# A change to a kernel

A Trainium2 kernel in raw Bass. Each change is traced through the code before it is run; then its result is given, and at the end why.

## The inputs

From the reference program:

~~~python
D_MODEL = 1024
BATCH = 1
SEQ = 512
DEPTH = 2
CTX_LEN = 256
GRID_W = 64
HEAD_DIM = 64
D_MIX = D_MODEL
GROUP_W = D_MIX // 4
Q_BLOCK = 128
ROPE_THETA = 10000.0
NORM_EPS = 1e-6
D_FF = 2816
MLA_HEADS = 4
MLA_Q_RANK = 256
MLA_KV_RANK = 128
MLA_NOPE = 64
MLA_ROPE = 32
MLA_V = 64
RWKV_HEADS = 4
RWKV_N = 64
RWKV_W_LORA = 32
RWKV_A_LORA = 32
RWKV_G_LORA = 64
RWKV_LNX_EPS = 64e-5
NA_HEADS = 4
NA_WIN_R = 8
NA_WIN_C = 16
GQA_Q_HEADS = 4
GQA_KV_HEADS = 2
MLA_COLS = MLA_Q_RANK + MLA_KV_RANK + MLA_ROPE
RWKV_COLS = 3 * GROUP_W + 2 * RWKV_W_LORA + 2 * RWKV_A_LORA + RWKV_G_LORA
NA_COLS = 3 * GROUP_W
GQA_COLS = (GQA_Q_HEADS + 2 * GQA_KV_HEADS) * HEAD_DIM
N_IN_COLS = MLA_COLS + RWKV_COLS + NA_COLS + GQA_COLS
MIX_SPLITS = [MLA_COLS, MLA_COLS + RWKV_COLS, MLA_COLS + RWKV_COLS + NA_COLS]
kernel_name = 'hybrid_parallel_group_diffusion_trunk'
~~~

The reference program's inputs, by name, type and shape:

~~~text
x: float32 [1, 512, 1024]
c: float32 [1, 1024]
ctx: float32 [1, 256, 1024]
c_ctx: float32 [1024]
w_mod: float32 [2, 1024, 9216]
b_mod: float32 [2, 9216]
norm_ffn1: float32 [2, 1024]
ffn1_w_gu: float32 [2, 1024, 5632]
ffn1_w_down: float32 [2, 2816, 1024]
norm_mix: float32 [2, 1024]
w_in: float32 [2, 1024, 2656]
w_out: float32 [2, 1024, 1024]
mla_q_norm: float32 [2, 256]
mla_kv_norm: float32 [2, 128]
mla_w_uq: float32 [2, 256, 384]
mla_w_ukv: float32 [2, 128, 512]
mla_qn: float32 [2, 96]
mla_kn: float32 [2, 96]
rwkv_shift: float32 [2, 2, 960]
rwkv_w0: float32 [2, 2, 256]
rwkv_w2: float32 [2, 2, 32, 256]
rwkv_a0: float32 [2, 2, 256]
rwkv_a2: float32 [2, 2, 32, 256]
rwkv_g2: float32 [2, 64, 256]
rwkv_k_k: float32 [2, 256]
rwkv_k_a: float32 [2, 256]
rwkv_r_k: float32 [2, 4, 64]
rwkv_lnx_g: float32 [2, 256]
rwkv_lnx_b: float32 [2, 256]
na_qn: float32 [2, 64]
na_kn: float32 [2, 64]
na_rpb: float32 [2, 4, 15, 31]
gqa_qn: float32 [2, 64]
gqa_kn: float32 [2, 64]
norm_ffn2: float32 [2, 1024]
ffn2_w_gu: float32 [2, 1024, 5632]
ffn2_w_down: float32 [2, 2816, 1024]
~~~

## The kernel

This version passes the check below. Parts that the changes do not touch are left out, as marked.

~~~python
from contextlib import ExitStack
import numpy as np
import concourse.bass as bass
from concourse import mybir
F32 = mybir.dt.float32
F32R = mybir.dt.float32r
ACT = mybir.ActivationFunctionType
ALU = mybir.AluOpType
AXX = mybir.AxisListType.X
P = 128
D_MODEL, SEQ, CTX, DEPTH, D_FF = 1024, 512, 256, 2, 2816
GRID_W, GRID_R, HEAD = 64, 8, 64
KD = D_MODEL // P
NT = SEQ + CTX
# ... lines 15 to 18 left out
NFH = NF // 2
NTT = NT // P
# ... lines 21 to 24 left out
CH = 64
NCH = NT // CH
G_DECAY = float(np.exp(-0.5))
# ... lines 28 to 40 left out
CONSTS = ["ident", "ones", "ones64", "center64", "rot_g", "rot_m", "ident2", "sel_sums", "spread_a", "spread_b", "spread_c"]
class Signal:
    def __init__(self, sem, first=0):
        self.sem, self.base = sem, first
    def at(self, n):
        return self.base + n
    def phase_end(self, n):
        self.base += n
def build_trunk(nc, A):
    with ExitStack() as ctx:
# ... lines 51 to 53 left out
        R_G = R_N + 2 * KD * NTP * 4
        R_W = R_G + 2 * NFH * NT * 4
        R_T = R_W + 6 * NFH * P * 4
        arena_size = nc.sbuf_usable_end - start
        ctx.enter_context(nc.sbuf_tensor("arena", [P, (arena_size - 64) // 4], F32))
        place = {"T": R_T}
        def at(name, shape, off, dt=F32):
            return nc.alloc_sbuf_tensor_at(name, shape, dt, offset=off)
        def tmp(name, shape, dt=F32):
            n = 4 * int(np.prod(shape[1:]))
            t = at(name, shape, place["T"], dt)
            place["T"] += (n + 31) // 32 * 32
            assert place["T"] <= start + arena_size, (name, place["T"])
            return t
        TOK = NT * 4
# ... lines 69 to 85 left out
        K_ = {n: const[:, i, :] for i, n in enumerate(CONSTS)}
# ... lines 87 to 90 left out
        small = tmp("small", [P, 16])
# ... lines 92 to 107 left out
        ps = ctx.enter_context(nc.psum_tensor("ps", [P, 8, 512], F32))
# ... lines 109 to 119 left out
        def sem(name, first=0):
            return Signal(ctx.enter_context(nc.semaphore(name)), first)
# ... lines 122 to 147 left out
        EPS, LN_Q64, LN_Q96, EPS_KK, EPS_LNX, FOLD, LN_HALF, HALF_COL, HEAD_INV, HEAD_EPS, HEAD_LNC = 0, 1, 2, 3, 4, 5, 7, 8, 9, 10, 11
# ... lines 149 to 277 left out
                    act.dma_start(small[:, :], A["small"]).then_inc(setup_loaded.sem, 16)
# ... lines 279 to 802 left out
        mix_loaded = sem("mix_loaded")
# ... lines 804 to 812 left out
        def qkv(l):
# ... lines 814 to 816 left out
            slots = [psf[:, 1024 * i:1024 * i + NT] for i in range(3)]
# ... lines 818 to 822 left out
            spans = ((0, 512), (512, NT))
# ... lines 824 to 849 left out
            with nc.Block() as block:
# ... lines 851 to 857 left out
                def _(act):
# ... lines 859 to 876 left out
                    def rstds(rows, last, n):
                        act.wait_ge(hsq_summed.sem, sums_until(last))
                        act.activation(head_ln[rows, :], sq_sums[rows, :], ACT.Ln, bias=small[rows, HEAD_EPS:HEAD_EPS + 1],
                                       scale=small[rows, HEAD_INV:HEAD_INV + 1]).then_inc(head_ln_done.sem, 1)
# ... lines 881 to 891 left out
                    act.activation(head_ln[:, :], slots[U_KV_SUM % 3], ACT.Ln, bias=small[:, EPS:EPS + 1],
                                   scale=1.0 / P).then_inc(slot_freed[U_KV_SUM % 3].sem, 1)
# ... lines 894 to 924 left out
                def _(pe):
# ... lines 926 to 937 left out
                    def turn(b):
                        j, x0, x1 = turns[b]
                        out = fill(U_TURN[b])
                        for x in range(x0, x1):
                            mm = pe.transpose(out[:, (x - x0) * P:(x - x0 + 1) * P], value_cols(j, x), K_["ident"])
                        mm.then_inc(v_turned.sem, 1)
# ... lines 944 to 1124 left out
        def attention(l, nt):
# ... lines 1126 to 1176 left out
            with nc.Block() as block:
                @block.tensor
                def _(pe):
                    def scores(n):
                        emptied = n - 1 if n >= 1 and one_bank(n) and one_bank(n - 1) else n
                        spans = range(len(qk(n, 0)[1]))
# ... lines 1183 to 1192 left out
                    def turn(n, i):
                        pe.wait_ge(exp_ready[i].sem, exp_ready[i].at(n + 1))
                        for c, kts in enumerate(key_tiles(n)):
                            if 2 * n + i >= 1:
                                pe.wait_ge(probs_t_ready[c].sem, probs_t_ready[c].at(2 * n + i))
                            for x, kt in enumerate(kts):
                                mm = pe.transpose(ps[:, 4 + c, x * P:(x + 1) * P], probs[:, buf(n, i), kt * P:(kt + 1) * P],
                                                  K_["ident"])
                            mm.then_inc(probs_turned[c].sem, 1)
# ... lines 1202 to 1240 left out
                def _(act):
                    def exps(n, i):
# ... lines 1243 to 1245 left out
                        if scaled_by_act(n):
                            act.activation(stats[:, b:b + 1], stats[:, 12 + b:13 + b], ACT.Copy,
                                           scale=head_rstd[:, qt, stat:stat + 1]).then_inc(max_scaled.sem, 1)
# ... lines 1249 to 1253 left out
                        act.activation(probs[:, b, 0:nk], ps_s(n, i), ACT.Exp, bias=stats[:, b:b + 1],
                                       scale=head_rstd[:, qt, stat:stat + 1],
# ... lines 1256 to 1384 left out
        N_MASK = 11
        masks = tmp("masks", [P, 2, N_MASK, CH])
# ... lines 1387 to 1394 left out
        UNITS = 2 * NTT
        x_inv = at("x_inv", [P, UNITS, CH], R_G)
        xt_inv = at("xt_inv", [P, UNITS, CH], R_G + 2 * TOK)
        ar = at("ar", [P, 3, NT], R_G + 12 * TOK)
        bk = at("bk", [P, 2, NT], R_G + 15 * TOK)
        bk_end = at("bk_end", [P, 2, NT], R_G + 17 * TOK)
        a_mv = at("a_mv", [P, UNITS, P], R_G + 19 * TOK)
        b_nat = at("b_nat", [P, NTT, P], R_G + 21 * TOK)
        r_eff = at("r_eff", [P, NT], R_G)
        y_loc = at("y_loc", [P, NT], R_G + TOK)
        trans = at("trans", [P, NCH, CH], R_G + 2 * TOK)
        s_add = at("s_add", [P, NCH, CH], R_G + 3 * TOK)
# ... lines 1407 to 1415 stand in the diff
        v_step = sem("vector_step")
        a_step = sem("scalar_step")
        tanh_done, kk_raw = sem("tanh_done"), sem("kk_raw")
        sums_ready, rsq_ready = sem("head_sums_ready"), sem("head_rsqrt_ready")
        lora_ready, gate_tanh, exps_in, exps_out = sem("lora_ready"), sem("gate_tanh"), sem("exp_args"), sem("exp_done")
        gate_parts, decay_summed = sem("gate_parts"), sem("decay_summed")
        lora_loaded, scan_loaded = sem("lora_loaded"), sem("scan_loaded")
        features, features_end, rest_ready = sem("features"), sem("features_to_end"), sem("rest_ready")
# ... lines 1424 to 1430 stand in the diff
        state_ready, state_mm, y_ready, round_done = (sem("state_ready"), sem("state_product"), sem("y_ready"),
                                                      sem("round_done"))
        fin_ps, fin_v, fin_a = sem("final_products"), sem("final_vector"), sem("final_scalar")
        def rwkv(l, nt, following):
            ROUNDS = [(hp, d) for hp in range(2) for d in range(2)]
            SEGS = (LAT, CTXT)
            K_OF, R_OF, V_OF = U_RW + 2, U_RW, U_RW + 4
            slots = [psf[:, i * 1024:i * 1024 + NT] for i in range(4)]
            GROUPS, LEVELS = 3, 6
            UG = UNITS // GROUPS
# ... lines 1441 to 1447 stand in the diff
            def sum_decays(dve, r):
                dve.wait_ge(gate_parts.sem, gate_parts.at(3 * r + 1))
                if r >= 1:
                    dve.wait_ge(exps_out.sem, exps_out.at(5 * r))
                dve.tensor_tensor_scan(f[3][:, :], scan_ones[:, :], f[2][:, :], 0.0, ALU.mult,
                                       ALU.add).then_inc(decay_summed.sem, 1)
            def feature_products(eng, link, r):
                hp, d = ROUNDS[r]
                rho = ar[:, 1 + r % 2, :]
                c3 = lambda x: x[:, :].rearrange("p (a b) -> p a b", b=CH)
                eng.wait_ge(decay_summed.sem, decay_summed.at(r + 1))
# ... lines 1459 to 1483 left out
            def first_features(dve, link):
# ... lines 1485 to 1497 left out
                link(dve.tensor_tensor(f[1][:, :], f[1][:, :], u[:, K_OF, :], ALU.mult))
                dve.wait_ge(rsq_ready.sem, rsq_ready.at(1))
                dve.tensor_tensor(kk_n[:, 0, :], kk_n[:, 0, :], y_sum[0][:, :], ALU.mult).then_inc(kk_raw.sem, 1)
                dve.wait_ge(exps_out.sem, exps_out.at(2))
                dve.tensor_tensor(rho, rho, u[:, R_OF, :], ALU.mult)
                dve.wait_ge(kk_raw.sem, kk_raw.at(3))
                dve.wait_ge(exps_in.sem, exps_in.at(1))
                link(dve.tensor_tensor(f[2][:, :], f[0][:, :], kk_n[:, 0, :], ALU.mult))
                dve.wait_ge(exps_out.sem, exps_out.at(3))
                dve.tensor_tensor(ar[:, 0, :], ar[:, 0, :], kk_n[:, 0, :], ALU.mult)
                link(dve.tensor_tensor(bk[:, 1, :], bk[:, 0, :], f[1][:, :], ALU.mult))
# ... lines 1509 to 1525 stand in the diff
                @block.sync
                def _(sp):
                    sp.dma_start(lora[:, :], A["lora"][l]).then_inc(lora_loaded.sem, 16)
                    sp.dma_start(scan_ones[:, :], A["scan"]).then_inc(scan_loaded.sem, 16)
                    sp.dma_start(masks[:, :, :, :], A["masks"]).then_inc(mix_loaded.sem, 16)
# ... lines 1531 to 1533 left out
                def _(act):
                    own = [0]
                    def link(ins):
                        own[0] += 1
                        ins.then_inc(a_step.sem, 1)
                        act.wait_ge(a_step.sem, a_step.at(own[0]))
                    act.activation(u[0:64, U_WA, :], u[0:64, U_WA, :], ACT.Tanh).then_inc(tanh_done.sem, 1)
                    act.activation(u[0:64, U_GD, :], u[0:64, U_GD, :], ACT.Tanh, scale=0.5).then_inc(tanh_done.sem, 1)
                    def copy_mv(r):
# ... lines 1543 to 1548 stand in the diff
                            act.wait_ge(lora_ready.sem, lora_ready.at(2 * r + i + 1))
# ... lines 1550 to 1563 stand in the diff
                    def key_norm(hp):
# ... lines 1565 to 1588 stand in the diff
                                src = src.rearrange("p (a b) -> p a b", b=64)
                            else:
# ... lines 1591 to 1612 stand in the diff
                        act.wait_ge(chunk_ready.sem, chunk_ready.at(2 * r + 2))
                        act.activation(chunked(y_loc), by_chunk(0), ACT.Copy).then_inc(yloc_copied.sem, 1)
                        for i in range(NCH - 1):
                            act.wait_ge(state_mm.sem, state_mm.at(r * (NCH - 1) + i + 1))
                            act.activation(state[:, (i + 1) % 2, :], ps[:, 2 + i % 2, 0:CH], ACT.Copy).then_inc(state_ready.sem, 1)
                        if r + 1 < len(ROUNDS):
                            copy_natural(r + 1)
                    act.preload_act_table_set("natural_log_exp_and_others")
                    for hp in range(2):
                        act.wait_ge(fin_ps.sem, fin_ps.at(3 + hp))
                        act.activation(f[2 + hp][:, :], slots[1 - hp], ACT.Square).then_inc(fin_a.sem, 1)
                    for hp in range(2):
                        act.wait_ge(fin_ps.sem, fin_ps.at(5 + 2 * hp))
                        link(act.activation(f[2 + hp][:, :], slots[1 - hp], ACT.Ln, bias=small[:, EPS_LNX:EPS_LNX + 1],
                                            scale=1.0 / HEAD))
                        act.activation(f[2 + hp][:, :], f[2 + hp][:, :], ACT.Exp, scale=-0.5).then_inc(fin_a.sem, 1)
                @block.tensor
                def _(pe):
                    def low_rank(r):
                        hp, d = ROUNDS[r]
                        for i in range(2):
                            q = slice(64 * i + 32 * d, 64 * i + 32 * d + 32)
                            for a, e in spans:
                                mm = pe.matmul(slots[i][:, a:e], lora[q, hp * P:(hp + 1) * P], u[q, U_WA, a:e],
                                               start=True, stop=True)
# ... lines 1638 to 1647 stand in the diff
                        for tt in range(NTT):
                            t = slice(tt * P, (tt + 1) * P)
                            mm = pe.transpose(turn_slot(i)[:, t], src[:, t], K_["ident"])
                        mm.then_inc(nat_turned.sem, 1)
                    def score_tile(r, tt):
                        if tt == 0:
                            pe.wait_ge(features.sem, features.at(r + 1))
# ... lines 1655 to 1659 left out
                        for i in range(2):
                            for j, b in ((0, 0), (1, 1), (0, 1), (1, 0)):
                                c = slice(tt * P + b * CH, tt * P + (b + 1) * CH)
                                mm = pe.matmul(ps[hr(b), score_bank(tt) + j, i * P:(i + 1) * P], bk[hr(j), i, c],
                                               ar[hr(j), 0:2 + r % 2:1 + r % 2, c], start=True, stop=True)
# ... lines 1665 to 1667 left out
                    low_rank(0)
                    for hp in range(2):
                        pe.wait_ge(kk_squared.sem, kk_squared.at(hp + 1))
                        for a, e in spans:
                            mm = pe.matmul(slots[2 + hp][:, a:e], K_["ones64"], y_sum[hp][:, a:e], start=True, stop=True)
                        mm.then_inc(sums_ready.sem, 1)
                    pe.wait_ge(rsq_ready.sem, rsq_ready.at(2))
# ... lines 1675 to 1733 stand in the diff
                                               a_mv[hr(b), n, :], start=True, stop=True)
                            if n % UG == UG - 1:
                                mm.then_inc(w_ready.sem, 1)
                        pe.wait_ge(w_copied.sem, w_copied.at(GROUPS * (r + 1)))
                        for c in range(NCH):
                            tt, b = c // 2, c % 2
                            cc = slice(tt * CH, (tt + 1) * CH)
                            for j in range(2):
                                n = 2 * tt + j
                                pe.matmul(ps[hr(j), 2 + b, cc], neg_w[hr(b), n, 0:64], b_nat[hr(b), tt, hr(j)],
# ... lines 1744 to 1806 left out
                def _(dve):
                    own = [0]
                    def link(ins):
                        own[0] += 1
                        ins.then_inc(v_step.sem, 1)
                        dve.wait_ge(v_step.sem, v_step.at(own[0]))
# ... lines 1813 to 1821 left out
                    dve.tensor_scalar(u[0:64, U_GD, :], u[0:64, U_GD, :], 0.5, 0.5, ALU.mult,
                                      ALU.add).then_inc(tanh_done.sem, 1)
                    dve.wait_ge(scan_loaded.sem, scan_loaded.at(16))
                    first_features(dve, link)
                    dve.wait_ge(mix_loaded.sem, mix_loaded.at(16))
                    def mask_scores(r):
                        d = ROUNDS[r][1]
                        for tt in range(NTT):
                            bank = score_bank(tt)
                            dve.wait_ge(wkv_scores.sem, wkv_scores.at(r * NTT + tt + 1))
                            dve.tensor_tensor(sc[:, 2 * tt:2 * tt + 2, :, :].rearrange("p n a b -> p n (a b)"),
# ... lines 1833 to 1872 stand in the diff
                            dve.wait_ge(features.sem, features.at(r + 1))
                            for k in range(2):
                                dve.scalar_tensor_tensor(out=f[4 + k][:, :], in0=u[:, R_OF + k, :], scalar=col("rk", k),
                                                         in1=kd_sum[k][:, :], op0=ALU.mult, op1=ALU.mult).then_inc(fin_v.sem, 1)
                        dve.wait_ge(w_ready.sem, w_ready.at(GROUPS * (r + 1)))
                        i2 = K_["ident2"][:, 0:CH].rearrange("p (a b) -> p a b", a=1).broadcast_to([P, NCH, CH])
                        cd = chunk_decay[:, r % 2, :].rearrange("p (a b) -> p a b", b=1).broadcast_to([P, NCH, CH])
                        dve.wait_ge(exps_out.sem, exps_out.at(5 * r + 5))
                        link(dve.tensor_tensor(trans[:, :, :], i2, cd, ALU.mult))
                        dve.wait_ge(chunk_ready.sem, chunk_ready.at(2 * r + 1))
                        dve.tensor_tensor(trans[:, :, :].rearrange("p (t b) c -> p t b c", b=2), by_chunk(2),
                                          trans[:, :, :].rearrange("p (t b) c -> p t b c", b=2),
                                          ALU.add).then_inc(trans_ready.sem, 1)
                        dve.wait_ge(chunk_ready.sem, chunk_ready.at(2 * r + 2))
# ... lines 1887 to 1901 stand in the diff
                    def bonus(hp):
                        dve.wait_ge(fin_ps.sem, fin_ps.at(1 + hp))
                        dve.tensor_tensor(f[4 + hp][:, :], slots[2 + hp], u[:, V_OF + hp, :], ALU.mult).then_inc(fin_v.sem, 1)
# ... lines 1905 to 1908 left out
                    for hp in range(2):
# ... lines 1910 to 1916 left out
                        dve.tensor_tensor(mix[:, 2 + hp, :], f[hp][:, :], slots[2 + hp], ALU.mult).then_inc(fin_v.sem, 1)
                    own_v[0] = own[0]
                @block.gpsimd
                def _(pool):
                    own = [0]
                    def link(ins):
                        own[0] += 1
                        ins.then_inc(p_step.sem, 1)
                        pool.wait_ge(p_step.sem, p_step.at(own[0]))
# ... lines 1926 to 1942 stand in the diff
                x.phase_end(n)
        own_v, own_p = [0], [0]
# ... lines 1945 to 1951 left out
        for l in range(DEPTH):
            last = l == DEPTH - 1
# ... lines 1954 to 1976 left out
def layout(x, c, ctx, c_ctx, w_mod, b_mod, norm_ffn1, ffn1_w_gu, ffn1_w_down, norm_mix, w_in, w_out,
# ... lines 1978 to 1985 left out
    A = {}
    xt = np.concatenate([x[0], ctx[0]], 0)
# ... lines 1988 to 2037 left out
def constants():
    f = np.float32
    eye = np.eye(P, dtype=f)
# ... lines 2041 to 2043 left out
        at = offset
# ... lines 2045 to 2068 left out
    A = {"consts": np.ascontiguousarray(np.stack([mats[n] for n in CONSTS], 1))}
    small = np.zeros((P, 16), f)
    small[:, 0:5] = np.array([1e-6, np.log(HEAD ** -0.5), np.log(MLA_D ** -0.5), 1e-12, 64e-5])
    small[[0, 32, 64, 96], 5] = 1
    small[[1, 33, 65, 97], 6] = 1
# ... lines 2074 to 2099 left out
    M = []
    for d in range(2):
        before = (i[:, None] < i[None, :]) if d == 0 else (i[:, None] > i[None, :])
# ... lines 2103 to 2110 left out
    A["masks"] = np.ascontiguousarray(np.tile(np.stack(M).astype(f).transpose(2, 0, 1, 3), (2, 1, 1, 1)))
    return A
def kernel(**inputs):
# ... lines 2114 to 2117 left out
    A = {n: nc.dram_tensor(n, a.shape, mybir.dt.from_np(a.dtype), kind="ExternalInput").ap()
         for n, a in arrays.items()}
    A["yT"] = nc.dram_tensor("yT", (P, KD, SEQ), F32, kind="ExternalOutput").ap()
# ... lines 2121 to 2124 left out
~~~

## The check

Each version is built for the chip and then run in the instruction-level simulator with its race detector on. The run must end, and the outputs must be finite and agree with the reference within bounds. A version can fail by a data race, a semaphore race, a deadlock, NaN or inf, wrong values, a read of memory that it has not written, or a refusal by the build. The simulator fills memory that was never written with NaN and refuses most reads of bytes that still belong to an earlier tile.

## Change 1, to the kernel above

~~~diff
--- before.py
+++ after.py
@@ -1407,9 +1407,11 @@
         sc = at("sc", [P, UNITS, 4, CH], R_W)
         lx = at("lx", [P, UNITS, CH], R_W + 8 * TOK)
         neg_w = at("neg_w", [P, UNITS, P], R_W + 8 * TOK)
+        step_lo = [at(f"step_lo{i}", [P, UNITS, CH], R_W + k * TOK) for i, k in enumerate((8, 4, 5, 6, 7))]
         v_rw = at("v_rw", [P, NTT, P], R_W + 10 * TOK)
         f = [at(f"f{i}", [P, NT], R_N + (KD + k) * TOK) for i, k in enumerate((0, 1, 4, 5, 6, 7))]
         f.append(tmp("f6", [P, NT]))
+        step_lo.append(tmp("step_lo5", [P, UNITS, CH]))
         y_sum = [at(f"y_sum{i}", [P, NT], R_N + (2 + i) * TOK) for i in range(2)]
         kd_sum = [at(f"kd_sum{i}", [P, NT], R_N + (KD + 2 + i) * TOK) for i in range(2)]
         p_step = sem("pool_step")
@@ -1424,7 +1426,8 @@
         halves_ready, kk_squared = sem("halves_ready"), sem("kk_squared")
         nat_turned, nat_copied = sem("nat_turned"), sem("nat_copied")
         wkv_scores, wkv_masked = sem("wkv_scores"), sem("wkv_masked")
-        lx_ready, lx_masked, step_ready, x_ready = sem("lx_ready"), sem("lx_masked"), sem("inv_step"), sem("x_ready")
+        lx_ready, t_ready, step_ready = sem("lx_ready"), sem("t_ready"), sem("inv_step")
+        x_ready, xt_ready, lo_masked = sem("x_ready"), sem("xt_ready"), sem("step_blocks_masked")
         mv_ready, mv_copied, w_ready, w_copied = sem("mv_ready"), sem("mv_copied"), sem("w_ready"), sem("w_copied")
         chunk_ready, reff_ready, yloc_copied, trans_ready, sadd_copied = (
             sem("chunk_products"), sem("r_eff_ready"), sem("y_loc_copied"), sem("trans_ready"), sem("s_add_copied"))
@@ -1441,7 +1444,10 @@
             CTX_CH = list(range(SEQ // CH, NCH))
             LAT_CH = list(range(SEQ // CH))
             ORDER = [CTX_CH + LAT_CH, CTX_CH[::-1] + LAT_CH[::-1]]
+            STEPS = GROUPS * (LEVELS - 1)
+            MASK_OPS = GROUPS * LEVELS
             hr = lambda j: slice(64 * j, 64 * j + 64)
+            of_group = lambda g: slice(g * UG, (g + 1) * UG)
             by_chunk = lambda bank: ps[:, bank:bank + 2, 0:NTT * CH].rearrange("p b (t c) -> p t b c", c=CH)
             chunked = lambda x: x.rearrange("p (t b c) -> p t b c", b=2, c=CH)
             spans = ((0, 512), (512, NT))
@@ -1509,17 +1515,38 @@
                 dve.tensor_tensor(bk[:, 0, :], bk[:, 0, :], f[2][:, :], ALU.mult).then_inc(features.sem, 1)
                 dve.wait_ge(rsq_ready.sem, rsq_ready.at(2))
                 dve.tensor_tensor(kk_n[:, 1, :], kk_n[:, 1, :], y_sum[1][:, :], ALU.mult).then_inc(kk_raw.sem, 1)
+            def step_blocks(pool, r, li, g):
+                d = ROUNDS[r][1]
+                mask = masks[:, d, 5:6, :] if li == 0 else masks[:, 1 - d, 5 + li:6 + li, :]
+                pool.wait_ge(wkv_masked.sem, wkv_masked.at(r * NTT + 2 * g + 2))
+                pool.tensor_tensor(step_lo[li][:, of_group(g), :], sc[:, of_group(g), 0, :], mask.broadcast_to([P, UG, CH]),
+                                   ALU.mult).then_inc(lo_masked.sem, 1)
             def first_ends(pool, link):
                 c3 = lambda x: x[:, :].rearrange("p (a b) -> p a b", b=CH)
                 total = f[3][:, CH - 1::CH].rearrange("p (a b) -> p a b", b=1).broadcast_to([P, NCH, CH])
                 pool.wait_ge(features.sem, features.at(1))
                 pool.tensor_tensor(c3(f[5]), total, c3(f[3]), ALU.subtract).then_inc(rest_ready.sem, 1)
                 link(pool.tensor_copy(kd_sum[0][:, :], f[1][:, :]))
+                step_blocks(pool, 0, 0, 0)
                 pool.wait_ge(exps_out.sem, exps_out.at(4))
                 link(pool.tensor_tensor(bk_end[:, 1, :], bk_end[:, 0, :], f[1][:, :], ALU.mult))
+                for g in range(1, GROUPS):
+                    step_blocks(pool, 0, 0, g)
                 pool.tensor_tensor(bk_end[:, 0, :], bk_end[:, 0, :], f[2][:, :], ALU.mult).then_inc(features_end.sem, 1)
+                for li in range(1, LEVELS):
+                    for g in range(GROUPS):
+                        step_blocks(pool, 0, li, g)
             def turn_slot(i):
                 return slots[2 - i % 2]
+            TURNED = [range(0 if d == 0 else 1, 4) for _, d in ROUNDS]
+            turns_before = [sum(len(TURNED[q]) for q in range(r)) for r in range(len(ROUNDS) + 1)]
+            def turns_until(r, i):
+                return turns_before[r] + i + 1 - TURNED[r][0]
+            def masked_until(r, li, g):
+                return r * MASK_OPS + (li * GROUPS + g if r == 0 else g * LEVELS + li) + 1
+            def first_step(g):
+                c = g % 2 * UG * CH
+                return [ps[:, 6 + k, c:c + UG * CH].rearrange("p (a b) -> p a b", b=CH) for k in range(2)]
             def score_bank(tt):
                 return 4 + 2 * (tt % 2)
             with nc.Block() as block:
@@ -1543,6 +1570,7 @@
                         act.wait_ge(mv_ready.sem, mv_ready.at(r + 1))
                         act.activation(a_mv[:, :, 64:128], slots[2].rearrange("p (a b) -> p a b", b=64),
                                        ACT.Copy).then_inc(mv_copied.sem, 1)
+                    half = small[:, HALF_COL:HALF_COL + 1]
                     def gate_tanhs(r):
                         hp, d = ROUNDS[r]
                         for i in range(2):
@@ -1550,14 +1578,15 @@
                             c = 4 * i + 2 * d + hp
                             act.activation(f[i][:, :], slots[i], ACT.Tanh, scale=0.5,
                                            bias=half_bias[:, c:c + 1]).then_inc(gate_tanh.sem, 1)
-                        if r == 0:
-                            return
-                        half = small[:, HALF_COL:HALF_COL + 1]
+                    def gate_decay(r):
                         act.wait_ge(gate_tanh.sem, gate_tanh.at(2 * r + 1))
                         act.activation(f[2][:, :], f[0][:, :], ACT.Identity, scale=0.5, bias=half).then_inc(gate_parts.sem, 1)
+                    def gate_rate(r):
                         act.wait_ge(gate_tanh.sem, gate_tanh.at(2 * r + 2))
                         act.wait_ge(gate_parts.sem, gate_parts.at(3 * r + 1))
                         act.activation(f[0][:, :], f[1][:, :], ACT.Identity, scale=0.5, bias=half).then_inc(gate_parts.sem, 1)
+                    def gate_key(r):
+                        hp = ROUNDS[r][0]
                         act.wait_ge(gate_parts.sem, gate_parts.at(3 * r + 2))
                         act.activation(f[1][:, :], f[1][:, :], ACT.Identity, scale=half_ka[:, hp:hp + 1],
                                        bias=ka_mid[:, hp:hp + 1]).then_inc(gate_parts.sem, 1)
@@ -1565,24 +1594,24 @@
                         act.wait_ge(sums_ready.sem, sums_ready.at(hp + 1))
                         link(act.activation(y_sum[hp][:, :], slots[2 + hp], ACT.Ln, bias=small[:, EPS_KK:EPS_KK + 1]))
                         act.activation(y_sum[hp][:, :], y_sum[hp][:, :], ACT.Exp, scale=-0.5).then_inc(rsq_ready.sem, 1)
-                    def decays(r):
-                        hp, d = ROUNDS[r]
-                        before, through, rest = (f[4], f[3], f[5]) if d == 0 else (f[5], f[6], f[4])
+                    def spans_of(r):
+                        return (f[4], f[3], f[5]) if ROUNDS[r][1] == 0 else (f[5], f[6], f[4])
+                    def decays_to(r):
+                        before, through, _ = spans_of(r)
                         if r >= 1:
-                            act.wait_ge(nat_turned.sem, nat_turned.at(4 * r))
+                            act.wait_ge(nat_turned.sem, nat_turned.at(turns_before[r]))
                         act.wait_ge(exps_in.sem, exps_in.at(r + 1))
                         act.activation(ar[:, 0, :], before[:, :], ACT.Exp, scale=-G_DECAY).then_inc(exps_out.sem, 1)
                         act.activation(ar[:, 1 + r % 2, :], through[:, :], ACT.Exp, scale=-G_DECAY).then_inc(exps_out.sem, 1)
-                        act.activation(bk[:, 0, :], through[:, :], ACT.Exp, scale=G_DECAY).then_inc(exps_out.sem, 1)
-                        if r == 0:
-                            key_norm(1)
-                            act.wait_ge(rest_ready.sem, rest_ready.at(1))
-                        act.activation(bk_end[:, 0, :], rest[:, :], ACT.Exp, scale=-G_DECAY).then_inc(exps_out.sem, 1)
+                    def growth(r):
+                        act.activation(bk[:, 0, :], spans_of(r)[1][:, :], ACT.Exp, scale=G_DECAY).then_inc(exps_out.sem, 1)
+                    def decays_on(r):
+                        act.activation(bk_end[:, 0, :], spans_of(r)[2][:, :], ACT.Exp, scale=-G_DECAY).then_inc(exps_out.sem, 1)
                         act.activation(chunk_decay[:, r % 2, :], f[3][:, CH - 1::CH], ACT.Exp,
                                        scale=-G_DECAY).then_inc(exps_out.sem, 1)
                     def copy_natural(r):
-                        for i in range(4):
-                            act.wait_ge(nat_turned.sem, nat_turned.at(4 * r + i + 1))
+                        for i in TURNED[r]:
+                            act.wait_ge(nat_turned.sem, nat_turned.at(turns_until(r, i)))
                             src = turn_slot(i)
                             if i == 1:
                                 dst = a_mv[:, :, 0:64]
@@ -1591,22 +1620,47 @@
                                 dst = (v_rw, None, b_nat, k_nat)[i][:, :, :].rearrange("p a b -> p (a b)")
                             act.activation(dst, src, ACT.Copy).then_inc(nat_copied.sem, 1)
                     act.wait_ge(halves_ready.sem, halves_ready.at(3))
+                    def transposes_out(r, li):
+                        for g in range(GROUPS):
+                            act.wait_ge(step_ready.sem, step_ready.at(r * STEPS + GROUPS * (li - 1) + g + 1))
+                            act.activation(xt_inv[:, of_group(g), :],
+                                           ps[:, 3 + g, 0:UG * CH].rearrange("p (a b) -> p a b", b=CH),
+                                           ACT.Copy).then_inc(xt_ready.sem, 1)
                     gate_tanhs(0)
                     act.preload_act_table_set("natural_log_exp_and_others")
                     key_norm(0)
-                    decays(0)
+                    decays_to(0)
+                    growth(0)
+                    key_norm(1)
+                    act.wait_ge(rest_ready.sem, rest_ready.at(1))
+                    decays_on(0)
                     copy_natural(0)
                     for r, (hp, d) in enumerate(ROUNDS):
-                        if r + 1 < len(ROUNDS):
+                        more = r + 1 < len(ROUNDS)
+                        if more:
                             gate_tanhs(r + 1)
                         copy_mv(r)
-                        if r + 1 < len(ROUNDS):
-                            decays(r + 1)
+                        if more:
+                            gate_decay(r + 1)
+                        transposes_out(r, 1)
+                        if more:
+                            gate_rate(r + 1)
+                        transposes_out(r, 2)
+                        if more:
+                            gate_key(r + 1)
+                        transposes_out(r, 3)
+                        transposes_out(r, 4)
+                        if more:
+                            decays_to(r + 1)
+                        transposes_out(r, 5)
+                        if more:
+                            growth(r + 1)
                         for g in range(GROUPS):
-                            gs = slice(g * UG, (g + 1) * UG)
                             act.wait_ge(w_ready.sem, w_ready.at(GROUPS * r + g + 1))
-                            act.activation(neg_w[:, gs, :], ps[:, 2 + g, :].rearrange("p (a b) -> p a b", b=P),
+                            act.activation(neg_w[:, of_group(g), :], ps[:, 2 + g, :].rearrange("p (a b) -> p a b", b=P),
                                            ACT.Copy, scale=-1.0).then_inc(w_copied.sem, 1)
+                        if more:
+                            decays_on(r + 1)
                         act.wait_ge(chunk_ready.sem, chunk_ready.at(2 * r + 1))
                         act.activation(s_add[:, :, :].rearrange("p (t b) c -> p t b c", b=2), by_chunk(4),
                                        ACT.Copy).then_inc(sadd_copied.sem, 1)
@@ -1638,10 +1692,10 @@
                             mm.then_inc(lora_ready.sem, 1)
                     def turn(r, i):
                         hp = ROUNDS[r][0]
-                        if i == 0:
+                        if i in (0, 2):
                             pe.wait_ge(wkv_masked.sem, wkv_masked.at(r * NTT + NTT - 1))
-                        if i >= 2:
-                            pe.wait_ge(nat_copied.sem, nat_copied.at(4 * r + i - 1))
+                        if i >= 2 and i - 2 in TURNED[r]:
+                            pe.wait_ge(nat_copied.sem, nat_copied.at(turns_until(r, i - 2)))
                         if i == 2:
                             pe.wait_ge(features_end.sem, features_end.at(r + 1))
                         src = (u[:, V_OF + hp, :], ar[:, 0, :], bk_end[:, 0, :], bk_end[:, 1, :])[i]
@@ -1675,59 +1729,70 @@
                     for tt in range(NTT):
                         score_tile(0, tt)
                     for r, (hp, d) in enumerate(ROUNDS):
-                        for i in range(2):
+                        for i in range(TURNED[r][0], 2):
                             turn(r, i)
                         pe.wait_ge(wkv_masked.sem, wkv_masked.at((r + 1) * NTT))
-                        X0, M0, S0 = r * GROUPS * LEVELS, r * GROUPS * (LEVELS - 1), r * GROUPS * (LEVELS - 1)
-                        for li in range(LEVELS):
+                        for g in range(GROUPS):
+                            pe.wait_ge(lo_masked.sem, lo_masked.at(masked_until(r, 0, g)))
+                            if g >= 2:
+                                pe.wait_ge(x_ready.sem, x_ready.at(r * STEPS + g - 1))
+                            x, xt = first_step(g)
+                            for i in range(UG):
+                                n = g * UG + i
+                                for b in range(2):
+                                    pe.matmul(x[hr(b), i, :], step_lo[0][hr(b), n, :], K_["ident"][hr(b), hr(b)], start=True,
+                                              stop=True)
+                                for b in range(2):
+                                    mm = pe.matmul(xt[hr(1 - b), i, :], K_["ident"][hr(b), hr(b)], step_lo[0][hr(b), n, :],
+                                                   start=True, stop=True)
+                            mm.then_inc(lx_ready.sem, 1)
+                            if g >= 1:
+                                turn(r, g + 1)
+                        if r >= 1:
+                            pe.wait_ge(round_done.sem, round_done.at(r))
+                        pe.wait_ge(nat_copied.sem, nat_copied.at(turns_until(r, 3)))
+                        if r + 1 < len(ROUNDS):
+                            low_rank(r + 1)
+                        for n in range(UNITS):
+                            for b in range(2):
+                                mm = pe.matmul(slots[2][hr(b), n * CH:(n + 1) * CH], sc[hr(b), n, 2, :],
+                                               v_rw[hr(b), n // 2, hr(n % 2)], start=True, stop=True)
+                        mm.then_inc(mv_ready.sem, 1)
+                        for li in range(1, LEVELS):
+                            last = li == LEVELS - 1
                             for g in range(GROUPS):
                                 q = GROUPS * li + g
-                                if li >= 1:
-                                    pe.wait_ge(x_ready.sem, x_ready.at(X0 + q - GROUPS + 1))
-                                if q >= 2:
-                                    if q - 2 < GROUPS:
-                                        pe.wait_ge(x_ready.sem, x_ready.at(X0 + q - 1))
-                                    else:
-                                        pe.wait_ge(lx_masked.sem, lx_masked.at(M0 + q - 1 - GROUPS))
+                                pe.wait_ge(x_ready.sem, x_ready.at(r * STEPS + q - GROUPS + 1))
+                                pe.wait_ge(lo_masked.sem, lo_masked.at(masked_until(r, li, g)))
+                                if li == 1 and g == 0:
+                                    pe.wait_ge(x_ready.sem, x_ready.at(r * STEPS + GROUPS))
+                                if q - 2 >= GROUPS:
+                                    pe.wait_ge(t_ready.sem, t_ready.at(r * STEPS + q - 2 - GROUPS + 1))
                                 for i in range(UG):
                                     n = g * UG + i
                                     for b in range(2):
-                                        mm = pe.matmul(ps[hr(b), 6 + q % 2, i * CH:(i + 1) * CH], sc[hr(b), n, 0, :],
-                                                       K_["ident"][hr(b), hr(b)] if li == 0 else x_inv[hr(b), n, :],
-                                                       start=True, stop=True)
+                                        mm = pe.matmul(ps[hr(1 - b), 6 + q % 2, i * CH:(i + 1) * CH], step_lo[li][hr(b), n, :],
+                                                       x_inv[hr(b), n, :], start=True, stop=True)
                                 mm.then_inc(lx_ready.sem, 1)
-                                if li == 0 and g >= 1:
-                                    turn(r, g + 1)
-                            if li == 0:
-                                if r >= 1:
-                                    pe.wait_ge(round_done.sem, round_done.at(r))
-                                pe.wait_ge(nat_copied.sem, nat_copied.at(4 * r + 4))
-                                if r + 1 < len(ROUNDS):
-                                    low_rank(r + 1)
-                                for n in range(UNITS):
-                                    for b in range(2):
-                                        mm = pe.matmul(slots[2][hr(b), n * CH:(n + 1) * CH], sc[hr(b), n, 2, :],
-                                                       v_rw[hr(b), n // 2, hr(n % 2)], start=True, stop=True)
-                                mm.then_inc(mv_ready.sem, 1)
-                                continue
                             if li == 1:
                                 if r + 1 < len(ROUNDS):
                                     pe.wait_ge(gate_tanh.sem, gate_tanh.at(2 * (r + 1) + 2))
                                 pe.wait_ge(mv_copied.sem, mv_copied.at(r + 1))
                             for g in range(GROUPS):
-                                pe.wait_ge(lx_masked.sem, lx_masked.at(M0 + GROUPS * (li - 1) + g + 1))
+                                pe.wait_ge(t_ready.sem, t_ready.at(r * STEPS + GROUPS * (li - 1) + g + 1))
+                                if li >= 2:
+                                    pe.wait_ge(xt_ready.sem, xt_ready.at(r * STEPS + GROUPS * (li - 2) + g + 1))
                                 for i in range(UG):
                                     n = g * UG + i
                                     o = slice(i * CH, (i + 1) * CH)
-                                    if li < LEVELS - 1:
-                                        for b in range(2):
-                                            pe.matmul(ps[hr(b), g, o], xt_inv[hr(b), n, :], lx[hr(b), n, :], start=True,
-                                                      stop=True)
-                                    for b in range(2):
-                                        mm = pe.matmul(ps[hr(b), 3 + g, o], lx[hr(b), n, :], xt_inv[hr(b), n, :],
+                                    for b in (1, 0):
+                                        mm = pe.matmul(ps[hr(b if last else 1 - b), 3 + g, o], lx[hr(1 - b), n, :],
+                                                       xt_inv[hr(1 - b), n, :], start=True, stop=True)
+                                    for b in (1, 0) if not last else ():
+                                        mm = pe.matmul(ps[hr(b), g, o], xt_inv[hr(1 - b), n, :], lx[hr(1 - b), n, :],
                                                        start=True, stop=True)
                                 mm.then_inc(step_ready.sem, 1)
-                        pe.wait_ge(x_ready.sem, x_ready.at(X0 + GROUPS * LEVELS))
+                        pe.wait_ge(xt_ready.sem, xt_ready.at((r + 1) * STEPS))
                         for n in range(UNITS):
                             for b in range(2):
                                 mm = pe.matmul(psf[hr(b), 1024 + n * P:1024 + (n + 1) * P], xt_inv[hr(b), n, :],
@@ -1833,40 +1898,40 @@
                                               ps[:, bank:bank + 2, 0:4 * CH],
                                               masks[:, d:d + 1, 0:4, :].rearrange("p o a b -> p o (a b)").broadcast_to(
                                                   [P, 2, 4 * CH]), ALU.mult).then_inc(wkv_masked.sem, 1)
+                    def sum_outputs(r):
+                        hp, d = ROUNDS[r]
+                        dve.wait_ge(y_ready.sem, y_ready.at(r + 1))
+                        dve.wait_ge(yloc_copied.sem, yloc_copied.at(r + 1))
+                        if d == 0:
+                            dve.tensor_tensor(y_sum[hp][:, :], slots[0], y_loc[:, :], ALU.add).then_inc(round_done.sem, 1)
+                        else:
+                            link(dve.tensor_tensor(y_loc[:, :], slots[0], y_loc[:, :], ALU.add))
+                            dve.tensor_tensor(y_sum[hp][:, :], y_sum[hp][:, :], y_loc[:, :],
+                                              ALU.add).then_inc(round_done.sem, 1)
+                        dve.wait_ge(round_done.sem, round_done.at(r + 1))
                     mask_scores(0)
                     for r, (hp, d) in enumerate(ROUNDS):
-                        dve.wait_ge(wkv_masked.sem, wkv_masked.at((r + 1) * NTT))
-                        M0, S0 = r * GROUPS * (LEVELS - 1), r * GROUPS * (LEVELS - 1)
                         eye = K_["ident2"][:, 0:CH].rearrange("p (a b) -> p a b", a=1).broadcast_to([P, UG, CH])
-                        def mask(i):
-                            return masks[:, d, i:i + 1, :].broadcast_to([P, UG, CH])
                         for g in range(GROUPS):
-                            gs = slice(g * UG, (g + 1) * UG)
-                            dve.tensor_tensor(xt_inv[:, gs, :], sc[:, gs, 0, :], mask(5), ALU.mult)
+                            x, xt = first_step(g)
                             dve.wait_ge(lx_ready.sem, lx_ready.at(r * GROUPS * LEVELS + g + 1))
-                            link(dve.tensor_tensor(x_inv[:, gs, :], ps[:, 6 + g % 2, 0:UG * CH].rearrange("p (a b) -> p a b", b=CH),
-                                                   mask(4), ALU.mult))
-                            dve.tensor_tensor(xt_inv[:, gs, :], xt_inv[:, gs, :], eye, ALU.add)
-                            dve.tensor_tensor(x_inv[:, gs, :], x_inv[:, gs, :], eye, ALU.add).then_inc(x_ready.sem, 1)
+                            dve.tensor_tensor(xt_inv[:, of_group(g), :], eye, xt, ALU.add)
+                            dve.tensor_tensor(x_inv[:, of_group(g), :], eye, x, ALU.add).then_inc(x_ready.sem, 1)
+                        if r >= 1:
+                            sum_outputs(r - 1)
                         for li in range(1, LEVELS):
                             for g in range(GROUPS):
                                 q = GROUPS * li + g
-                                gs = slice(g * UG, (g + 1) * UG)
                                 dve.wait_ge(lx_ready.sem, lx_ready.at(r * GROUPS * LEVELS + q + 1))
-                                dve.tensor_tensor(lx[:, gs, :], ps[:, 6 + q % 2, 0:UG * CH].rearrange("p (a b) -> p a b", b=CH),
-                                                  mask(5 + li), ALU.mult).then_inc(lx_masked.sem, 1)
+                                dve.tensor_tensor(lx[:, of_group(g), :], eye,
+                                                  ps[:, 6 + q % 2, 0:UG * CH].rearrange("p (a b) -> p a b", b=CH),
+                                                  ALU.subtract).then_inc(t_ready.sem, 1)
                             if li == 2 and r + 1 < len(ROUNDS):
                                 sum_decays(dve, r + 1)
-                            for g in range(GROUPS):
-                                gs = slice(g * UG, (g + 1) * UG)
-                                dve.wait_ge(step_ready.sem, step_ready.at(S0 + GROUPS * (li - 1) + g + 1))
-                                dve.wait_ge(x_ready.sem, x_ready.at(r * GROUPS * LEVELS + GROUPS * (li - 1) + g + 1))
-                                if li < LEVELS - 1:
-                                    dve.tensor_tensor(x_inv[:, gs, :], x_inv[:, gs, :],
-                                                      ps[:, g, 0:UG * CH].rearrange("p (a b) -> p a b", b=CH), ALU.subtract)
-                                dve.tensor_tensor(xt_inv[:, gs, :], xt_inv[:, gs, :],
-                                                  ps[:, 3 + g, 0:UG * CH].rearrange("p (a b) -> p a b", b=CH),
-                                                  ALU.subtract).then_inc(x_ready.sem, 1)
+                            for g in range(GROUPS if li < LEVELS - 1 else 0):
+                                dve.wait_ge(step_ready.sem, step_ready.at(r * STEPS + GROUPS * (li - 1) + g + 1))
+                                dve.tensor_copy(x_inv[:, of_group(g), :],
+                                                ps[:, g, 0:UG * CH].rearrange("p (a b) -> p a b", b=CH)).then_inc(x_ready.sem, 1)
                         dve.memset(state[:, 0, :], 0.0).then_inc(state_ready.sem, 1)
                         if r == len(ROUNDS) - 1:
                             dve.wait_ge(exps_out.sem, exps_out.at(5 * r + 5))
@@ -1887,15 +1952,7 @@
                         dve.tensor_tensor(chunked(r_eff), by_chunk(6), chunked(ar[:, 1 + r % 2, :]), ALU.add).then_inc(reff_ready.sem, 1)
                         if r + 1 < len(ROUNDS):
                             mask_scores(r + 1)
-                        dve.wait_ge(y_ready.sem, y_ready.at(r + 1))
-                        dve.wait_ge(yloc_copied.sem, yloc_copied.at(r + 1))
-                        if d == 0:
-                            dve.tensor_tensor(y_sum[hp][:, :], slots[0], y_loc[:, :], ALU.add).then_inc(round_done.sem, 1)
-                        else:
-                            link(dve.tensor_tensor(y_loc[:, :], slots[0], y_loc[:, :], ALU.add))
-                            dve.tensor_tensor(y_sum[hp][:, :], y_sum[hp][:, :], y_loc[:, :],
-                                              ALU.add).then_inc(round_done.sem, 1)
-                        dve.wait_ge(round_done.sem, round_done.at(r + 1))
+                    sum_outputs(len(ROUNDS) - 1)
                     def gained(hp):
                         dve.wait_ge(fin_a.sem, fin_a.at(1 + hp))
                         dve.tensor_scalar(f[hp][:, :], slots[1 - hp], col("lg", hp), None, ALU.mult).then_inc(fin_v.sem, 1)
@@ -1926,17 +1983,21 @@
                     for hp in range(2):
                         pool.wait_ge(kk_raw.sem, kk_raw.at(hp + 1))
                         pool.tensor_tensor(y_sum[hp][:, :], kk_n[:, hp, :], kk_n[:, hp, :], ALU.mult).then_inc(kk_squared.sem, 1)
+                    pool.wait_ge(mix_loaded.sem, mix_loaded.at(16))
                     first_ends(pool, link)
                     for r in range(1, len(ROUNDS)):
                         feature_products(pool, link, r)
+                        for g in range(GROUPS):
+                            for li in range(LEVELS):
+                                step_blocks(pool, r, li, g)
                     own_p[0] = own[0]
             LINKS_A = 2 + 2
             for x, n in ((lora_loaded, 16), (scan_loaded, 16), (mix_loaded, 16), (a_step, LINKS_A), (v_step, own_v[0]), (p_step, own_p[0]),
                          (tanh_done, 3), (rest_ready, 1), (halves_ready, 3), (kk_squared, 2), (kk_raw, 4), (rsq_ready, 2), (sums_ready, 2), (lora_ready, 8), (gate_tanh, 8),
-                         (gate_parts, 12), (decay_summed, 4), (exps_in, 4), (exps_out, 20), (features, 4), (features_end, 4), (nat_turned, 16), (nat_copied, 16),
+                         (gate_parts, 12), (decay_summed, 4), (exps_in, 4), (exps_out, 20), (features, 4), (features_end, 4), (nat_turned, turns_before[-1]), (nat_copied, turns_before[-1]),
                          (wkv_scores, 4 * NTT), (wkv_masked, 4 * NTT), (lx_ready, 4 * GROUPS * LEVELS),
-                         (lx_masked, 4 * GROUPS * (LEVELS - 1)), (step_ready, 4 * GROUPS * (LEVELS - 1)),
-                         (x_ready, 4 * GROUPS * LEVELS), (mv_ready, 4), (mv_copied, 4), (w_ready, 4 * GROUPS), (w_copied, 4 * GROUPS),
+                         (t_ready, 4 * STEPS), (step_ready, 4 * STEPS), (lo_masked, 4 * MASK_OPS),
+                         (x_ready, 4 * STEPS), (xt_ready, 4 * STEPS), (mv_ready, 4), (mv_copied, 4), (w_ready, 4 * GROUPS), (w_copied, 4 * GROUPS),
                          (chunk_ready, 8), (reff_ready, 4), (yloc_copied, 4), (trans_ready, 4), (sadd_copied, 4),
                          (state_ready, 4 * NCH), (state_mm, 4 * (NCH - 1)), (y_ready, 4), (round_done, 4),
                          (fin_ps, 8), (fin_v, 8), (fin_a, 4)):
~~~

### Trace

1. The diff in order.
 - Buffers: `step_lo[0..4]` at `R_W` + 8, 4, 5, 6, 7 TOK, `step_lo5` in scratch.
 - Semaphores: `lx_masked` leaves; `t_ready`, `xt_ready`, `lo_masked` arrive.
 - Helpers: `step_blocks` on GpSimd masks `sc`; `TURNED` skips turn 0 when d = 1; `first_step(g)` gives views of banks 6 and 7.
 - ScalarE: gates and decays are split up; `transposes_out` copies banks 3..5 to `xt_inv`.
 - TensorE: level 0 writes both x and xt; later levels use `step_lo[li]` and swapped halves.
 - VectorE: level 0 adds eye, later levels form eye minus product, `sum_outputs` moves into the next round.
 - GpSimd waits for the masks; `phase_end` counts change.

2. Space and aliases. TOK = 3072 bytes and UNITS = 12, so `sc` takes 12·4·64·4 = 12288 bytes, TOK 0..3. Each `step_lo` takes one TOK. Slots 4..7 lie between `sc` and `lx` at 8. `step_lo[0]` shares bytes with `lx` and `neg_w`. Can `lx` overwrite it early? VectorE writes `lx` after `lx_ready` of q = 3, and the MATMULs that read `step_lo[0]` are q = 0..2. The Trainium skill's TensorE page says MATMULs complete in program order. The next round's GpSimd write needs `wkv_masked` of round r+1, which follows `chunk_ready.at(2 * r + 2)` on VectorE, after `neg_w` is read. Closed. Scratch growth is 3072 bytes; the total cannot be formed.

3. `lo_masked` order. Round 0 emits (0,0), (0,1), (0,2), then li 1..5 by g, so `li * GROUPS + g + 1` gives 1..18. Round 1 emits by g then li: li = 5, g = 2 gives 18 + 12 + 5 + 1 = 36. The phase end is 4·18 = 72. The counts agree.

4. Does GpSimd stall in `first_ends`? `step_blocks(pool, 0, 0, 0)` waits for `wkv_masked` 2. That needs scores, needing `features` 1, which comes from VectorE and does not need `bk_end`. ScalarE's `rest_ready` is raised before that block. Nothing circular appears.

5. Turn counts. `TURNED` lengths are 4, 3, 4, 3, so `turns_before` = [0, 4, 7, 11, 14]. `turns_until(1, 1)` = 5, `(1, 3)` = 7, `(3, 3)` = 14. For d = 1, `v_rw` at TOK 10 keeps the same `hp` data; `neg_w` ends at TOK 10. Turn 2 with no turn 0 before it uses banks 4,5 and waits for the fifth mask of the round, which empties tile 4. Turn 1 uses banks 2,3, apart from the score banks 4..7. The state chain last used them, but part of that tail is left out.

6. Algebra. Level 0: `x` is `step_lo[0]` transposed in half b; `xt` is `step_lo[0]` moved to half 1-b. Level li writes its product in half 1-b, then `T = eye - product`. `lx` and `xt_inv` in half 1-b give xt in half 1-b, or half b when `last`. `x` returns to half b. The last transpose therefore lies in half b, where the w product reads `xt_inv[hr(b), n, :]`. X·(I − MX) equals the old X − XMX. The mask contents are partly left out, but the transposed operand with `1 - d` is coherent.

7. Later-level PSUM. q = 3 waits for all three `x_ready`. q = 5 waits for `t_ready` 1, which is q = 3, the earlier user of bank 7. q = 6 waits for 2, which is q = 4 in bank 6. Banks 3..5 at li = 2 wait for `xt_ready` of li = 1; at li = 1 `mv_copied` covers 4,5 and the second `gate_tanh` covers 3. From li = 2 on, banks 0..2 are protected by the `x_ready` waits in the lx loop. These close by bank.

8. `sum_outputs(r - 1)` now comes after level 0 of round r. It reads `slots[0]`, banks 0,1, and `y_loc` at `R_G + TOK`. Level 0 writes banks 6,7 and `x_inv` at `R_G`, `xt_inv` at `R_G + 2 * TOK`. `low_rank(r + 1)` and all writes to banks 0,1 stand behind `round_done.at(r)`, or at r = 3 the later levels stand behind it too. No overlap.

9. ScalarE reordering. `gate_decay(r + 1)` rewrites `f[2]` after `gate_tanhs(r + 1)`, hence after `low_rank(r + 1)`, after turn 2 waited for `features_end`. `decays_on(r + 1)` reads `f[3]` before the next `sum_decays`, which waits for `exps_out.at(5 * r)`. `xt_inv` passes from VectorE to ScalarE through `x_ready`, the TensorE read and `step_ready`. It holds.

10. Level 0 PSUM by bank. `c = g % 2 * UG * CH` with UG = 4 gives c = 0, 256, 0. Bank 6 holds x and bank 7 holds xt for every g:
 - g = 0: banks 6 and 7, columns 0..255, all 128 partitions.
 - g = 1: banks 6 and 7, columns 256..511, all 128 partitions.
 - g = 2: banks 6 and 7, columns 0..255.
 The old code used bank `6 + q % 2`, so g = 0 and g = 1 were in different banks.

11. What holds TensorE's g = 1 write back from VectorE's g = 0 read? TensorE waits for `lo_masked.at(masked_until(r, 0, 1))` only; `if g >= 2` skips the `x_ready` wait. GpSimd raises `lo_masked` without regard to VectorE's adds. VectorE starts `dve.tensor_tensor(xt_inv..., eye, xt, ALU.add)` once `lx_ready` is r·18 + 1, while TensorE may issue g = 1 into the same bank 7, then VectorE reads bank 6. In rounds 1..3 GpSimd masks six li per group, so timing may part them, but no semaphore does.

12. g = 2 waits for `x_ready.at(r * STEPS + 1)`, the end of g = 0. VectorE may then be reading g = 1, columns 256..511 of banks 6 and 7, while TensorE writes columns 0..255 there. `turn(r, 2)` only sits between on TensorE and waits for nothing that shows g = 1 was added. The bytes are disjoint, so an address test alone finds nothing. The Trainium skill's PSUM page says two engines in one bank and quadrant at once collide even on disjoint columns, and that the guard must be by bank × quadrant.

13. Operand legality: each new VectorE add or subtract has one PSUM input, and `step_blocks` has SBUF operands only. That part is sound.

14. Weighing. Values, counts and waits elsewhere fit together. The remaining fault is step 11: an unordered TensorE write and VectorE read in banks 6 and 7, and step 12 repeats it in the same round. It depends on the check treating a bank as the unit. The forecast is a race reported as a PSUM bank conflict, first in level 0 of round 0; if disjoint columns were accepted, the version would likely pass.

Verdict before the run: it fails with a data race (chance of passing: 36 in 100).

### Result

The version failed with a data race.

~~~text
PsumBankConflict: PSUM bank conflict (core 0): DVE READ(ps) and the earlier PE WRITE(ps) both use PSUM bank 7, partitions 0-31, and nothing orders them: the earlier instruction is PE instruction #5293 and engine DVE is only synchronized with PE instructions through #5277.
Prior Instruction I-6557 :  PE Matmult out=[dt.float32@ps_set+4032:[[4096, 64], [1, 64]]] in=[dt.float32@step_lo0_148_set+49600:[[768, 64], [1, 64]], dt.float32@const_65_set+90176:[[1408, 64], [1, 64]]] start_tensor_calc=True stop_tensor_calc=True tile_size=(64, 64) tile_position=(64, 0)  update:S[lx_ready]++1
Current Instruction I-9833 : DVE TensorTensor wait:S[lx_ready]>=1 out=[dt.float32@xt_inv_135_set:[[768, 128], [1, 256]]] in=[dt.float32@const_65_set+768:[[1408, 128], [0, 4], [1, 64]], dt.float32@ps_set+3584:[[4096, 128], [1, 256]]] op=AluOpType.add 
~~~

## Trying a fix

Step 11 found this. In bank 7, `ps_set+4032` is column 448, the last `xt` MATMUL of g = 1 (PE #5293, 16 after #5277); `ps_set+3584` with `lx_ready` >= 1 is the g = 0 add. Each reuse, g = 2 included (step 12), must wait for the preceding group's `x_ready`.

~~~diff
--- before.py
+++ after.py
@@ -1735,6 +1735,6 @@
                         for g in range(GROUPS):
                             pe.wait_ge(lo_masked.sem, lo_masked.at(masked_until(r, 0, g)))
-                            if g >= 2:
-                                pe.wait_ge(x_ready.sem, x_ready.at(r * STEPS + g - 1))
+                            if g >= 1:
+                                pe.wait_ge(x_ready.sem, x_ready.at(r * STEPS + g))
                             x, xt = first_step(g)
                             for i in range(UG):
~~~

`x_ready` at r·15 + g follows both VectorE adds of group g - 1, so no read of banks 6 and 7 remains open. Those adds need only `lx_ready` already raised: no cycle, no count changes. Keeping x and xt in separate banks also keeps one TensorE row tile per bank and quadrant, which packing both into one bank would lose. The left-out lines and faults hidden behind the first report remain the risk. Chance of passing: 80 in 100.

The patched version passed the check.

The run confirms that no conflict is reported with waits for `x_ready` before g = 1 and g = 2; it did not test the two waits apart, and the patched version was not run on a chip. The patch cures the fault and keeps the rest of the change. It gives up the overlap of TensorE's fill of one level 0 group with VectorE's adds of the group before. With these waits, the alternating columns in `first_step` are no longer needed.

## Why change 1 failed

The deciding rule is from the Trainium skill's PSUM page: two engines in one bank and quadrant at once collide even on disjoint columns, raising an error and mostly returning wrong reads.

The old level 0 used `6 + q % 2`, so g = 0 and g = 1 had different banks, and g = 2 waited for `x_ready` of g = 0. A chip is exposed whenever the two overlap; not run there.

The trace in hindsight. Step 11 decided it, and it holds. The result settles the doubt of step 14: the checker does object, although columns 448..511 and 0..255 of the bank are disjoint.

Step 12's second gap, g = 2 against VectorE's reads of g = 1, is real in the failing code, though no run reported it by itself. The patched version closes it with `x_ready.at(r * STEPS + 2)` before g = 2.

Step 2 (last reads of `neg_w`), step 5 (the state chain's tail) and step 6 (mask contents) rested partly on left-out lines; the patched version's pass agrees with them.

To carry over. When a change makes each group write two PSUM banks where it used to alternate between them, list the banks of consecutive groups and require a wait on the reader's completion before the next group's first write; separate columns of one bank do not replace that wait.
